# Weaving the norm-statistic matmuls and the token-major transposes of h between the large matmuls on TensorE

A Trainium2 kernel in Tile, reviewed for correctness before it was run.

## The reference

~~~python
import math
import jax, jax.numpy as jnp
from jax import lax
import numpy as np
D_MODEL = 1024
BATCH = 1
SEQ = 512
DEPTH = 2
N_A_LAYERS = DEPTH // 2
N_B_LAYERS = DEPTH - N_A_LAYERS
CHUNK = 128
A_WIDTH = D_MODEL
A_GROUPS = 8
A_GROUP_DIM = A_WIDTH // A_GROUPS
HEAD_DIM = 64
N_Q_HEADS = D_MODEL // HEAD_DIM
N_KV_HEADS = 4
GQA_GROUP = N_Q_HEADS // N_KV_HEADS
WINDOW = 128
BLOCK = 128
D_FF = 2816
CONV_WIDTH = 3
PLE_DIM = 256
EPS = 1e-6
kernel_name = "yoco_gmlp_swa_sink_hybrid"
def _alibi_slopes(n):
    return np.array([2.0 ** (-8.0 * (h + 1) / n) for h in range(n)], dtype=np.float32)
def rmsnorm(x, g):
    xf = x.astype(jnp.float32)
    y = xf * lax.rsqrt(jnp.mean(xf * xf, axis=-1, keepdims=True) + EPS)
    return (y * g.astype(jnp.float32)).astype(x.dtype)
def mixer_a(xn, w_in, g_v, w_s, b_s, w_out):
    B, S, _ = xn.shape
    z = jax.nn.gelu(xn @ w_in)
    u, v = jnp.split(z, 2, axis=-1)
    v = rmsnorm(v, g_v)
    nc = S // CHUNK
    v = v.reshape(B, nc, CHUNK, A_GROUPS, A_GROUP_DIM)
    causal = jnp.tril(jnp.ones((CHUNK, CHUNK), dtype=bool))
    w = jnp.where(causal[None], w_s, jnp.zeros((), w_s.dtype)).astype(v.dtype)
    s = jnp.einsum('hts,bcshd->bcthd', w, v) + b_s.T.astype(v.dtype)[None, None, :, :, None]
    s = s.reshape(B, S, A_WIDTH)
    return (u * s) @ w_out
def shared_kv(h, g, w_kv):
    B, S, _ = h.shape
    nb = S // BLOCK
    kv = rmsnorm(h, g) @ w_kv
    k, v = jnp.split(kv, 2, axis=-1)
    def band(t):
        tb = t.reshape(B, nb, BLOCK, N_KV_HEADS, HEAD_DIM)
        prev = jnp.pad(tb[:, :-1], ((0, 0), (1, 0), (0, 0), (0, 0), (0, 0)))
        return jnp.concatenate([prev, tb], axis=2)
    return band(k), band(v)
def mixer_b(xn, w_q, sinks, w_o, kblk, vblk):
    B, S, _ = xn.shape
    nb = S // BLOCK
    q = (xn @ w_q).reshape(B, nb, BLOCK, N_KV_HEADS, GQA_GROUP, HEAD_DIM)
    scores = jnp.einsum('bnikgd,bnjkd->bnkgij', q.astype(jnp.float32),
                        kblk.astype(jnp.float32)) * (HEAD_DIM ** -0.5)
    i = jnp.arange(BLOCK)[:, None]
    j = jnp.arange(2 * BLOCK)[None, :]
    dist = i + BLOCK - j
    in_band = (dist >= 0) & (dist < WINDOW)
    blk = jnp.arange(nb)[:, None, None]
    valid = in_band[None] & ((blk > 0) | (j[None] >= BLOCK))
    slopes = jnp.asarray(_alibi_slopes(N_Q_HEADS)).reshape(N_KV_HEADS, GQA_GROUP)
    scores = scores - slopes[:, :, None, None] * dist.astype(jnp.float32)
    scores = jnp.where(valid[None, :, None, None], scores, -jnp.inf)
    sink = sinks.astype(jnp.float32).reshape(N_KV_HEADS, GQA_GROUP)[:, :, None, None]
    m = jnp.maximum(jnp.max(scores, axis=-1, keepdims=True), sink)
    e = jnp.exp(scores - m)
    probs = e / (jnp.sum(e, axis=-1, keepdims=True) + jnp.exp(sink - m))
    out = jnp.einsum('bnkgij,bnjkd->bnikgd', probs.astype(vblk.dtype), vblk)
    return out.reshape(B, S, N_Q_HEADS * HEAD_DIM) @ w_o
def conv_ffn(xn, w_up, conv_w, conv_b, w_down):
    S = xn.shape[1]
    h = xn @ w_up
    hp = jnp.pad(h, ((0, 0), (CONV_WIDTH - 1, 0), (0, 0)))
    c = conv_b + sum(hp[:, t:t + S] * conv_w[t] for t in range(CONV_WIDTH))
    g, u = jnp.split(c, 2, axis=-1)
    return (jax.nn.silu(g) * u) @ w_down
def per_layer_embed(h, p_i, g_norm, w_in, w_gate, b_gate):
    gate = jax.nn.sigmoid(rmsnorm(h, g_norm) @ w_gate + b_gate)
    return (p_i @ w_in) * gate
def setup_inputs(seed: int = 0) -> dict:
    key = jax.random.key(seed)
    ks = jax.random.split(key, 26)
    f32 = jnp.float32
    def nrm(k, shape, scale):
        return jax.random.normal(k, shape, f32) * scale
    def gain(k, shape):
        return 1.0 + 0.02 * jax.random.normal(k, shape, f32)
    d = D_MODEL
    return {
        "x": nrm(ks[0], (BATCH, SEQ, d), 1.0),
        "p": nrm(ks[1], (DEPTH, BATCH, SEQ, PLE_DIM), 1.0),
        "norm_mix": gain(ks[2], (DEPTH, d)),
        "norm_ffn": gain(ks[3], (DEPTH, d)),
        "norm_ple": gain(ks[4], (DEPTH, d)),
        "norm_kv": gain(ks[5], (d,)),
        "norm_final": gain(ks[6], (d,)),
        "a_w_in": nrm(ks[7], (N_A_LAYERS, d, 2 * A_WIDTH), d ** -0.5),
        "a_norm_v": gain(ks[8], (N_A_LAYERS, A_WIDTH)),
        "a_w_s": nrm(ks[9], (N_A_LAYERS, A_GROUPS, CHUNK, CHUNK), CHUNK ** -0.5),
        "a_b_s": 1.0 + nrm(ks[10], (N_A_LAYERS, A_GROUPS, CHUNK), 0.02),
        "a_w_out": nrm(ks[11], (N_A_LAYERS, A_WIDTH, d), A_WIDTH ** -0.5),
        "w_kv": nrm(ks[12], (d, 2 * N_KV_HEADS * HEAD_DIM), d ** -0.5),
        "b_w_q": nrm(ks[13], (N_B_LAYERS, d, N_Q_HEADS * HEAD_DIM), d ** -0.5),
        "b_sinks": nrm(ks[14], (N_B_LAYERS, N_Q_HEADS), 0.5),
        "b_w_o": nrm(ks[15], (N_B_LAYERS, N_Q_HEADS * HEAD_DIM, d), (N_Q_HEADS * HEAD_DIM) ** -0.5),
        "f_w_up": nrm(ks[16], (DEPTH, d, 2 * D_FF), d ** -0.5),
        "f_conv_w": nrm(ks[17], (DEPTH, CONV_WIDTH, 2 * D_FF), CONV_WIDTH ** -0.5),
        "f_conv_b": nrm(ks[18], (DEPTH, 2 * D_FF), 0.01),
        "f_w_down": nrm(ks[19], (DEPTH, D_FF, d), D_FF ** -0.5),
        "ple_w_in": nrm(ks[20], (DEPTH, PLE_DIM, d), PLE_DIM ** -0.5),
        "ple_w_gate": nrm(ks[21], (DEPTH, d, d), d ** -0.5),
        "ple_b_gate": nrm(ks[22], (DEPTH, d), 0.01),
    }
def reference(x, p, norm_mix, norm_ffn, norm_ple, norm_kv, norm_final,
              a_w_in, a_norm_v, a_w_s, a_b_s, a_w_out,
              w_kv, b_w_q, b_sinks, b_w_o,
              f_w_up, f_conv_w, f_conv_b, f_w_down,
              ple_w_in, ple_w_gate, ple_b_gate):
    h = x
    kblk = None
    vblk = None
    for i in range(DEPTH):
        xn = rmsnorm(h, norm_mix[i])
        if i < N_A_LAYERS:
            a = i
            h = h + mixer_a(xn, a_w_in[a], a_norm_v[a], a_w_s[a], a_b_s[a], a_w_out[a])
        else:
            b = i - N_A_LAYERS
            h = h + mixer_b(xn, b_w_q[b], b_sinks[b], b_w_o[b], kblk, vblk)
        h = h + conv_ffn(rmsnorm(h, norm_ffn[i]), f_w_up[i], f_conv_w[i], f_conv_b[i], f_w_down[i])
        h = h + per_layer_embed(h, p[i], norm_ple[i], ple_w_in[i], ple_w_gate[i], ple_b_gate[i])
        if i == N_A_LAYERS - 1:
            kblk, vblk = shared_kv(h, norm_kv, w_kv)
    return rmsnorm(h, norm_final)
_drawn_inputs = setup_inputs
def setup_inputs(seed=0):
    import zlib
    import numpy as np
    out = dict(_drawn_inputs(seed))
    spreads = {}
    factors = {'norm_mix': 3.428,
     'norm_ffn': 3.746,
     'norm_ple': 64.0,
     'norm_kv': 8.0,
     'norm_final': 7.486,
     'a_norm_v': 7.98,
     'a_b_s': 5.419,
     'b_sinks': 22.768,
     'f_conv_b': 7.294,
     'ple_b_gate': 64.0}
    for name, (base, spread) in spreads.items():
        noise = np.random.default_rng([zlib.crc32(name.encode()), seed]).standard_normal(out[name].shape)
        drawn = base * np.exp(spread * noise) if base else spread * noise
        out[name] = __import__('jax').numpy.asarray(drawn.astype(out[name].dtype))
    for name, factor in factors.items():
        out[name] = (out[name] * factor).astype(out[name].dtype)
    return out
~~~

## The kernel before

This version passed the check below.

Parts that the change does not touch are left out, as marked.

~~~python
from contextlib import ExitStack
import concourse.bass as bass
import concourse.tile as tile
from concourse import mybir
from concourse._compat import with_exitstack
from concourse.masks import make_identity
F32 = mybir.dt.float32
F32R = mybir.dt.float32r
AF = mybir.ActivationFunctionType
ALU = mybir.AluOpType
P = 128
D = 1024
S = 512
KD = D // P
NC = S // P
FF = 2816
NJ = FF // P
PARTS = [(0, 8), (8, 15), (15, 22)]
SLOTS = 9
N = S // 2
HEADS = 16
HD = 64
GROUPS = 4
GQ = HEADS // GROUPS
EPS = 1e-6
FAR = 1e37
VEC = {}
# ... lines 28 to 35 left out
NVEC = _at
UNIT = 1024
WBUFS = 4
FIRST = [(0, 1), (1, 2), (2, 4), (4, 8)]
IDLE = 12
@with_exitstack
def tile_yoco(ctx: ExitStack, tc: tile.TileContext, t, out: bass.AP, out_b: bass.AP):
    nc = tc.nc
    const = ctx.enter_context(tc.tile_pool(name="const", bufs=1))
    hp = ctx.enter_context(tc.tile_pool(name="hp", bufs=1))
    xp = ctx.enter_context(tc.tile_pool(name="xp", bufs=1))
    ap = ctx.enter_context(tc.tile_pool(name="arena", bufs=1))
    wp = ctx.enter_context(tc.tile_pool(name="wp", bufs=1))
    mp = ctx.enter_context(tc.tile_pool(name="mp", bufs=1))
    tp = ctx.enter_context(tc.tile_pool(name="tp", bufs=2))
    mmp = ctx.enter_context(tc.tile_pool(name="mmp", bufs=8, space=bass.MemoryType.PSUM))
    def psum(name):
        return mmp.tile([P, S], F32, tag="mm", name=name)
    pieces = []
    def plan(ap_, n, cols, own=None):
        if own and len(own) > 1:
            m = n // len(own)
# ... lines 58 to 62 left out
    def plan_cols(w, n_chunks, kk, cols=256, k0=0):
        for c in range(n_chunks):
            plan(w[c, :, k0 * cols : (k0 + kk) * cols], kk * cols, cols)
    def plan_pair(w, k0, k1, own=None):
        a_ = w[:, :, k0 * 256 : k1 * 256].rearrange("c p (k n) -> p k c n", n=256)
        plan(a_, (k1 - k0) * S, S, own)
# ... lines 69 to 86 left out
    plan_ffn(0)
    plan_cols(t["w_gate"][0], 4, KD)
    plan_cols(t["w_kv"][0:1], 1, KD)
    plan_cols(t["w_q"][0:1], 1, KD)
    plan_cols(t["w_kv"][1:2], 1, KD)
    plan_cols(t["w_q"][1:4], 3, KD)
    plan_cols(t["w_o"], 4, KD)
    plan_ffn(1)
    free = [j % SLOTS for j in range(NJ, NJ + 8)]
    for c in range(2):
        for k0 in (0, 4):
            plan_pair(t["w_gate"][1, 2 * c : 2 * c + 2], k0, k0 + 4,
                      [(ap, f"ah{q}", f"al{q}") for q in free[k0 : k0 + 4]] if c else None)
    units = [(i, q, lo, n) for i, p in enumerate(pieces) for q, (lo, n) in enumerate(p[2])]
    raws, ready = {}, {}
    state = {"raw": 0, "unit": 0, "next": 0, "tags": [0, 1, 2], "turn": 0, "pt": 0}
    def load(upto, queue=nc.sync):
        while state["raw"] < min(upto, len(pieces)):
            j = state["raw"]
            a, m = pieces[j][:2]
            tags = state["tags"]
            r = wp.tile([P, 2 * UNIT], F32, tag=f"r{tags[state['turn'] % len(tags)]}", bufs=1, name=f"wraw{j}")
            state["turn"] += 1
            if len(a.shape) == 4:
                for c in range(2):
                    queue.dma_start(r[:, :m].rearrange("p (k c n) -> p k c n", c=2, n=256)[:, :, c], a[:, :, c])
            else:
                queue.dma_start(r[:, :m], a)
            raws[j] = r
            state["raw"] += 1
    def pump(upto):
        while state["unit"] < min(upto, len(units)):
            i, q, lo, n = units[state["unit"]]
            load(i + 1)
            u = state["unit"]
            own = pieces[i][3]
            if own:
                pool, *tags = own[q]
                wh, wl = (pool.tile([P, n], F32R, tag=tg, name=f"own{u}_{tg}") for tg in tags)
            else:
                wh = wp.tile([P, UNIT], F32R, tag="wh", bufs=WBUFS, name=f"wh{u}")
                wl = wp.tile([P, UNIT], F32R, tag="wl", bufs=WBUFS, name=f"wl{u}")
            src = raws[i][:, lo : lo + n]
            if u == 0:
                nc.vector.tensor_copy(wh[:, :n], src)
            else:
                nc.scalar.copy(wh[:, :n], src)
            nc.vector.tensor_sub(wl[:, :n], src, wh[:, :n].bitcast(F32))
            ready[u] = (wh, wl, n)
            state["unit"] += 1
    def take():
        u = state["next"]
        pump(u + 1)
        state["next"] += 1
        return ready.pop(u)
    def chunk(cols, kk, ahead=WBUFS):
        pump(state["next"] + ahead)
        parts = []
        while len(parts) < kk:
            wh, wl, n = take()
            parts += [(wh, wl, j * cols) for j in range(n // cols)]
        assert len(parts) == kk
        return parts
    def mm3(ps, parts, xs, c0, n=P, first=True, last=True):
        for k, ((wh, wl, off), (xh, xl)) in enumerate(zip(parts, xs)):
            a, b = off + c0, off + c0 + n
            st = first and k == 0
            en = last and k == len(parts) - 1
            nc.tensor.matmul(ps, wh[:, a:b], xh, start=st, stop=False)
            nc.tensor.matmul(ps, wh[:, a:b], xl, start=False, stop=False)
            nc.tensor.matmul(ps, wl[:, a:b], xh, start=False, stop=en)
    def mm3t(ps, xs, parts, c0, n, tok, first=True, last=True):
        for k, ((wh, wl, off), (xh, xl)) in enumerate(zip(parts, xs)):
            a, b = off + c0, off + c0 + n
            s = slice(tok * P, (tok + 1) * P)
            st = first and k == 0
            en = last and k == len(parts) - 1
            nc.tensor.matmul(ps, xh[:, s], wh[:, a:b], start=st, stop=False)
            nc.tensor.matmul(ps, xl[:, s], wh[:, a:b], start=False, stop=False)
            nc.tensor.matmul(ps, xh[:, s], wl[:, a:b], start=False, stop=en)
    vec = const.tile([P, NVEC], F32, name="vec")
    def v(name, i):
        c = VEC[name] + i
        return vec[:, c : c + 1]
    h = [hp.tile([P, S], F32, tag=f"h{k}", name=f"h{k}") for k in range(KD)]
    nc.sync.dma_start(vec[:, :KD], t["vec"][:, :KD])
    load(1, nc.scalar)
    for c in range(2):
        nc.sync.dma_start(h[0][:, c * N : (c + 1) * N], t["xT"][0][:, c * N : (c + 1) * N])
    for i, (k0, k1) in enumerate(FIRST[1:]):
        load(i + 2)
        for k in range(k0, k1):
            nc.sync.dma_start(h[k], t["xT"][k])
    nc.sync.dma_start(vec[:, KD:], t["vec"][:, KD:])
    one = const.tile([P, 1], F32, name="one")
    nc.vector.memset(one, 1.0)
    ones = const.tile([P, P], F32R, name="ones")
    nc.vector.tensor_copy(ones, one.to_broadcast([P, P]))
    nc.scalar.activation(const.tile([P, 1], F32, name="warm"), one, AF.Copy, scale=one)
    idle = tp.tile([P, S], F32R, tag="sq", name="idle")
    nc.vector.memset(idle.bitcast(F32), 1.0)
    ps = psum("idle")
    for i in range(IDLE):
        nc.tensor.matmul(ps, idle[:, :P], idle, start=True, stop=True)
    mean = const.tile([P, 1], F32, name="mean")
    nc.vector.memset(mean, 1.0 / D)
    minus_half = const.tile([P, NC], F32, name="minus_half")
    nc.vector.memset(minus_half, -0.5)
    ident = const.tile([P, P], F32, name="ident")
    make_identity(nc, ident)
    def split_scaled(src, g, hi, lo):
        nc.scalar.activation(hi, src, AF.Copy, scale=g)
        nc.vector.scalar_tensor_tensor(lo, src, g, hi.bitcast(F32), op0=ALU.mult, op1=ALU.subtract)
    def split(src, hi, lo):
        nc.scalar.copy(hi, src)
        nc.vector.tensor_sub(lo, src, hi.bitcast(F32))
    def xtiles(pool, pre, tags):
        res = []
        for k in range(KD):
            hi = pool.tile([P, S], F32R, tag=f"{tags}h{k}", name=f"{pre}h{k}")
            lo = pool.tile([P, S], F32R, tag=f"{tags}l{k}", name=f"{pre}l{k}")
            res.append((hi, lo))
        return res
    class Norm:
        def __init__(self, name, gains):
            self.name = name
            self.xs = [(xtiles(pool, f"{name}{i}", tags), g) for i, (pool, tags, g) in enumerate(gains)]
            self.acc = None
        def split(self, k, i):
            xs, g = self.xs[i]
            split_scaled(h[k], g(k), *xs[k])
        def square(self, k, eng=None):
            sq = tp.tile([P, S], F32, tag="sq", name=f"{self.name}sq{k}")
            nc.scalar.activation(sq, h[k], AF.Square)
            if self.acc is None:
                self.acc = sq
            else:
                acc = tp.tile([P, S], F32, tag="acc", name=f"{self.name}acc{k}")
                (eng or nc.gpsimd).tensor_add(acc, self.acc, sq)
                self.acc = acc
        def take(self, k):
            self.split(k, 0)
            self.square(k)
        def begin(self):
            ps = psum(f"{self.name}ms")
            for c in range(NC):
                nc.tensor.matmul(ps[:, c : c + 1], self.acc[:, c * P : (c + 1) * P], mean, start=True, stop=True)
            self.rt = inv_root(ps[:, :NC], self.name)
            return self.rt
        def rstd(self):
            r = tp.tile([P, S], F32, tag="rstd", name=f"{self.name}rstd")
            nc.scalar.copy(r, spread(self.rt, NC, self.name))
            return r
    def inv_root(ms, name, scale=1.0):
        n = ms.shape[1]
        m = const.tile([P, n], F32, tag=f"ms{n}", bufs=2, name=f"{name}m")
        nc.vector.tensor_scalar(m, ms, scale, EPS, op0=ALU.mult, op1=ALU.add)
        r = const.tile([P, n], F32, tag=f"rt{n}", bufs=2, name=f"{name}rt")
        nc.gpsimd.tensor_tensor(r, m, minus_half[:, :n], op=ALU.pow)
        return r
    def spread(r, n, name):
        dh = tp.tile([P, n, P], F32R, tag="acc", name=f"{name}dh")
        dl = tp.tile([P, n, P], F32R, tag="acc", name=f"{name}dl")
        ps = psum(f"{name}sp")[:, : n * P]
        for c in range(n):
            rc = r[:, c : c + 1]
            nc.vector.tensor_scalar_mul(dh[:, c, :], ident, rc)
            nc.vector.scalar_tensor_tensor(dl[:, c, :], ident, rc, dh[:, c, :].bitcast(F32),
                                           op0=ALU.mult, op1=ALU.subtract)
        for d, st, en in ((dh, True, False), (dl, False, True)):
            nc.tensor.matmul(ps, ones, d.rearrange("p a b -> p (a b)"), start=st, stop=en)
        return ps
    def slope(hd):
        return 2.0 ** (-8.0 * (hd + 1) / HEADS)
    def gain(name, l=0):
        return lambda k: v(name, l * KD + k)
    def dense_add(xs, kk, norm):
        for c in range(4):
            parts = chunk(256, kk)
            for j in range(2):
                m = 2 * c + j
                ps = psum(f"d{m}")
                mm3(ps, parts, xs, j * P)
                nc.vector.tensor_add(h[m], h[m], ps)
                if norm is not None:
                    norm.take(m)
    def ffn(l, norm, nxt):
        xs = norm.xs[0][0]
        rstds = []
        def up(j):
            parts = chunk(256, KD)
            pss, cs = [], []
            for s in range(2):
                ps = psum(f"up{j}_{s}")
                mm3(ps, parts, xs, s * P)
                pss.append(ps)
                if j == 0:
                    rstds.append((norm.begin, norm.rstd)[s]())
            for s, ps in enumerate(pss):
                hs = tp.tile([P, S], F32, tag="hs", name=f"hs{j}_{s}")
# ... lines 287 to 289 left out
                c = tp.tile([P, S], F32, tag=f"c{s}", name=f"c{j}_{s}")
# ... lines 291 to 294 left out
            a = tp.tile([P, S], F32, tag="sg", name=f"a{j}")
            nc.scalar.activation(a, cs[0], AF.Silu)
            nc.vector.tensor_mul(a, a, cs[1])
            hi = ap.tile([P, S], F32R, tag=f"ah{j % SLOTS}", name=f"ah{j}")
            lo = ap.tile([P, S], F32R, tag=f"al{j % SLOTS}", name=f"al{j}")
            split(a, hi, lo)
            return hi, lo
        act = [up(0)]
        pe = None
        for i, (j0, j1) in enumerate(PARTS):
            act += [up(j) for j in range(j0 + 1, j1)]
# ... lines 306 to 308 left out
            nact = [] if last else [up(j1)]
            dense_add(act, j1 - j0, nxt if last else None)
            act = nact
        return pe
    def ple_in(l):
        pw = chunk(S, 2)
        px = [(a[:, o : o + S], b[:, o : o + S]) for a, b, o in pw]
        pe = []
        for c in range(2):
            parts = chunk(256, 4)
            for q in range(2):
                pq = mp.tile([P, 2, S], F32, tag=f"m{2 * c + q}", name=f"pe{c}_{q}")
                for j in range(2):
                    ps = psum(f"pin{c}_{q}_{j}")
                    mm3(ps, parts[2 * q : 2 * q + 2], px, j * P)
                    nc.scalar.copy(pq[:, j, :], ps)
                    pe.append(pq[:, j, :])
        return pe
    def ple_in_both():
        pw = chunk(S, 2)
        px = [(a[:, o : o + S], b[:, o : o + S]) for a, b, o in pw]
        first = [(a[:, :N], b[:, :N]) for a, b in px]
        feat, tok = [], []
        for c in range(2):
            parts = chunk(256, 4)
            pf = mp.tile([P, 4, N], F32, tag=f"m{c}", name=f"pef{c}")
            for j in range(4):
                ps = psum(f"pinf{c}_{j}")[:, :N]
                mm3(ps, parts[j // 2 * 2 : j // 2 * 2 + 2], first, j % 2 * P)
                nc.scalar.copy(pf[:, j, :], ps)
                feat.append(pf[:, j, :])
            wh, wl = (x.rearrange("p (q k n) -> p q k n", q=2, k=2) for x in parts[0][:2])
            for i in range(2):
                if c == 0:
                    tok.append(mp.tile([P, D], F32, tag=f"m{2 + i}", name=f"pet{i}"))
                ps = psum(f"pint{c}_{i}")
                s = slice(N + i * P, N + (i + 1) * P)
                for k, (xh, xl) in enumerate(px):
                    nc.tensor.matmul(ps, xh[:, s], wh[:, :, k, :], start=k == 0, stop=False)
                    nc.tensor.matmul(ps, xl[:, s], wh[:, :, k, :], start=False, stop=False)
                    nc.tensor.matmul(ps, xh[:, s], wl[:, :, k, :], start=False, stop=k == 1)
                nc.scalar.copy(tok[i][:, c * S : (c + 1) * S], ps)
        return feat, tok
    def ple(l, norm, nxt, pe):
        xs = norm.xs[0][0]
        rstd, held = None, []
        for c in range(4):
            parts = chunk(256, KD)
            for j in range(2):
                ps = psum(f"gate{c}_{j}")
                mm3(ps, parts, xs, j * P)
                held.append((2 * c + j, ps))
                if c == 0:
                    rstd = (norm.begin, norm.rstd)[j]()
                if c or j:
                    for m, ps in held:
                        z = tp.tile([P, S], F32, tag="hs", name=f"z{m}")
                        nc.vector.tensor_mul(z, ps, rstd)
                        sg = tp.tile([P, S], F32, tag="sg", name=f"gs{m}")
# ... lines 368 to 371 left out
                    held = []
    n0 = Norm("n0", [(xp, "x", gain("norm_mix", 0))])
    xs = n0.xs[0][0]
    vps = [[psum(f"v0_{c}") for c in range(NC)]]
    for k0, k1 in FIRST:
        parts = chunk(S, k1 - k0, ahead=1)
        for k in range(k0, k1):
            if k:
                n0.split(k, 0)
            else:
                for c in range(2):
                    s = slice(c * N, (c + 1) * N)
                    split_scaled(h[0][:, s], v("norm_mix", 0), *(x[:, s] for x in xs[0]))
        for k in range(k0, k1):
            for c in range(NC):
                mm3t(vps[0][c], xs[k : k + 1], parts[k - k0 : k - k0 + 1], 0, S, c, k == 0, k == KD - 1)
    for k in range(KD):
        n0.square(k, nc.vector)
    vps.append([])
    parts = chunk(S, KD)
    for c in range(NC):
        vps[1].append(psum(f"v1_{c}"))
        mm3t(vps[1][c], xs, parts, 0, S, c)
        if c == 0:
            rt = n0.begin()
    near = const.tile([P, P], F32, name="near")
    nc.gpsimd.iota(near, pattern=[[1, P]], base=0, channel_multiplier=-1, allow_small_or_imprecise_dtypes=True)
    back = const.tile([P, P], F32, name="back")
    nc.gpsimd.memset(back, -1.0 * P)
    nc.gpsimd.affine_select(out=back, in_=back, pattern=[[1, P]], compare_op=ALU.is_ge,
                            fill=0.0, base=-1, channel_multiplier=-1)
    far = const.tile([P, P], F32, name="far")
    nc.gpsimd.tensor_add(far, near, back)
    nc.gpsimd.affine_select(out=near, in_=near, pattern=[[-1, P]], compare_op=ALU.is_ge,
                            fill=-FAR, base=0, channel_multiplier=1)
    own = const.tile([P, P], F32, name="own")
    nc.gpsimd.memset(own, 1.0)
    nc.gpsimd.affine_select(out=own, in_=own, pattern=[[-1, P]], compare_op=ALU.is_ge,
                            fill=0.0, base=0, channel_multiplier=1)
    nc.gpsimd.memset(back, 1.0)
    nc.gpsimd.affine_select(out=back, in_=back, pattern=[[-1, P]], compare_op=ALU.is_ge,
                            fill=0.0, base=-1, channel_multiplier=1)
    qscale = const.tile([P, KD], F32, name="qscale")
    for hd in range(HEADS):
        nc.gpsimd.memset(qscale[hd % 2 * HD : (hd % 2 + 1) * HD, hd // 2 : hd // 2 + 1], 1.0 / (8.0 * slope(hd)))
    wsT = mp.tile([P, 8, P], F32, tag="m4", name="wsT")
    nc.sync.dma_start(wsT, t["wsT"])
    bS = mp.tile([P, 8, P], F32, tag="m5", name="bS")
    nc.sync.dma_start(bS.rearrange("p a b -> p (a b)"), t["b_s"].partition_broadcast(P))
    sink = const.tile([P, HEADS], F32, name="sink")
    nc.sync.dma_start(sink, t["sinks"].partition_broadcast(P))
    nsink = const.tile([P, HEADS], F32, name="nsink")
# ... lines 424 to 426 left out
    zv = [mp.tile([P, D], F32, tag=f"m{c}", name=f"zv{c}") for c in range(NC)]
    ssv = const.tile([P, NC, 2], F32, name="ssv")
    for q in range(2):
        for c in range(NC):
            z = zv[c][:, q * S : (q + 1) * S]
            nc.scalar.activation(z, vps[q][c], AF.Gelu_apprx_tanh, scale=rt[:, c : c + 1])
            sq = tp.tile([P, S], F32, tag="sq", name=f"vsq{q}_{c}")
            nc.scalar.activation(sq, z, AF.Square, accum_out=ssv[:, c, q : q + 1])
        if q == 0:
            rstd = n0.rstd()
    sv = const.tile([P, NC], F32, name="sv")
    nc.vector.tensor_reduce(sv, ssv, axis=mybir.AxisListType.X, op=ALU.add)
    rv = inv_root(sv, "v", 1.0 / D)
    for c in range(NC):
        nc.vector.tensor_scalar_mul(zv[c], zv[c], rv[:, c : c + 1])
    us = []
    for c in range(4):
        parts = chunk(256, KD)
        ups = [psum(f"u{c}_{j}") for j in range(2)]
        for j in range(2):
            mm3(ups[j], parts, xs, j * P)
        for j in range(2):
            m = 2 * c + j
            ps = ups[j]
            z = tp.tile([P, S], F32, tag="hs", name=f"uz{m}")
            nc.vector.tensor_mul(z, ps, rstd)
            u = tp.tile([P, S], F32, tag="sg", name=f"u{m}")
            nc.scalar.activation(u, z, AF.Gelu_apprx_tanh)
            sp = psum(f"s{m}")
            for b in range(NC):
                nc.tensor.matmul(sp[:, b * P : (b + 1) * P], zv[b][:, m * P : (m + 1) * P], wsT[:, m, :],
                                 start=True, stop=True)
            s = tp.tile([P, S], F32, tag="c0", name=f"s{m}")
            nc.vector.scalar_tensor_tensor(
                s.rearrange("p (b t) -> p b t", b=NC), sp.rearrange("p (b t) -> p b t", b=NC), v("a_norm_v", m),
                bS[:, m : m + 1, :].to_broadcast([P, NC, P]), op0=ALU.mult, op1=ALU.add)
            nc.vector.tensor_mul(u, u, s)
            hi = ap.tile([P, S], F32R, tag=f"ah{m}", name=f"ush{m}")
            lo = ap.tile([P, S], F32R, tag=f"al{m}", name=f"usl{m}")
# ... lines 466 to 469 left out
    dram = ctx.enter_context(tc.tile_pool(name="dram", bufs=1, space=bass.MemoryType.DRAM))
    lines = dram.tile([KD, 2, P], F32, name="lines")
    turned = const.tile([KD, 2, P], F32, name="turned")
    ps = psum("turned")
    for i, (name, l) in enumerate((("ple_b_gate", 1), ("norm_final", 0))):
        c0 = VEC[name] + l * KD
        nc.tensor.transpose(ps[:KD, i * P : (i + 1) * P], vec[:, c0 : c0 + KD], ident)
    nc.vector.tensor_copy(turned, ps[:KD, : 2 * P].rearrange("m (i p) -> m i p", i=2))
    nc.sync.dma_start(lines, turned)
    npl = Norm("np0", [(xp, "x", gain("norm_ple", 0))])
    pe = ffn(0, nf, npl)
    nm = Norm("n1", [(ap, "a", gain("norm_kv")), (xp, "x", gain("norm_mix", 1))])
    ple(0, npl, nm, pe)
    xkv, xq = nm.xs[0][0], nm.xs[1][0]
    at = ctx.enter_context(tc.tile_pool(name="at", bufs=1))
    kh = [mp.tile([P, 2, S], F32R, tag=f"m{j}", name=f"kh{j}") for j in range(2)]
    kl = [mp.tile([P, 2, S], F32R, tag=f"m{2 + j}", name=f"kl{j}") for j in range(2)]
    sides = [slice(0, HD), slice(HD, P)]
    parts = chunk(256, KD)
    kps = [psum(f"k{j}") for j in range(2)]
    for k0, k1 in ((0, 6), (6, KD)):
        for j in range(2):
            mm3(kps[j], parts[k0:k1], xkv[k0:k1], j * P, first=k0 == 0, last=k1 == KD)
    for k in range(KD):
        nm.split(k, 1)
    rt = nm.begin()
    state["tags"] = [0, 1]
    parts = chunk(256, KD)
    qps = [psum(f"q0_{j}") for j in range(2)]
    mm3(qps[0], parts, xq, 0)
    rstd = nm.rstd()
    mm3(qps[1], parts, xq, P)
    for j in range(2):
        kf = tp.tile([P, S], F32, tag="acc", name=f"kf{j}")
        nc.vector.tensor_mul(kf, kps[j], rstd)
        for e in range(2):
            nc.scalar.copy(kh[j][sides[e], e, :], kf[sides[e], :])
            nc.sync.dma_start(kh[j][sides[1 - e], e, :].bitcast(F32), kh[j][sides[e], e, :].bitcast(F32))
        for e in range(2):
            nc.vector.tensor_sub(kl[j][sides[e], e, :], kf[sides[e], :], kh[j][sides[e], e, :].bitcast(F32))
            nc.sync.dma_start(kl[j][sides[1 - e], e, :].bitcast(F32), kl[j][sides[e], e, :].bitcast(F32))
    def queries(ps, g, j):
        qf = tp.tile([P, S], F32, tag="sq", name=f"qf{g}_{j}")
        m = 2 * g + j
        nc.vector.scalar_tensor_tensor(qf, ps, qscale[:, m : m + 1], rstd, op0=ALU.mult, op1=ALU.mult)
        res = [tp.tile([P, S], F32R, tag=("hs", "sg", "c0", "c1")[2 * j + e], name=f"q{g}_{j}_{e}")
               for e in range(2)]
        if g == 0:
            for e, q in enumerate(res):
                me, it = sides[e], sides[1 - e]
                nc.scalar.copy(q[me, :], qf[me, :])
                nc.vector.tensor_sub(q[it, :], qf[me, :], q[me, :].bitcast(F32))
            return res
        hi = tp.tile([P, S], F32, tag="acc", name=f"qhi{g}_{j}")
        nc.scalar.copy(hi.bitcast(F32R), qf)
        nc.vector.tensor_sub(qf.bitcast(F32R), qf, hi)
        for e, q in enumerate(res):
            me, it = sides[e], sides[1 - e]
            nc.sync.dma_start(q[me, :].bitcast(F32), hi[me, :])
            nc.sync.dma_start(q[it, :].bitcast(F32), qf[me, :])
        return res
    qs = {0: []}
    for j in range(2):
        qs[0] += queries(qps[j], 0, j)
    VW = (NC * GROUPS * 2 + 1) * HD
    vt = [wp.tile([P, VW], F32R, tag="r2", bufs=1, name="vth"), at.tile([P, VW], F32R, tag="vtl", name="vtl")]
    for x in vt:
        nc.gpsimd.memset(x[:, : VW - HD].rearrange("p (b w) -> p b w", w=2 * HD)[:, :, :HD].bitcast(F32), 0.0)
        nc.gpsimd.memset(x[:, VW - HD :].bitcast(F32), 0.0)
    nrt = const.tile([P, NC], F32, name="nrt")
    nc.vector.tensor_scalar_mul(nrt, rt, -1.0)
    prs = mp.tile([P, 2, GQ, P + 1], F32, tag="m4", name="prs")
    EW = ((NC - 1) * 2 + 1) * HD
    diffs, vdt = [], {}
    def differences():
        for g in range(GROUPS):
            if g < GROUPS - 1:
                diffs.append([ap.tile([P, EW], F32R, tag=f"a{x}{5 + g}", name=f"diff{x}{g}") for x in "hl"])
            else:
                lastd = mp.tile([P, 2, EW], F32R, tag="m5", name="lastd")
# ... lines 550 to 553 left out
        for g in range(GROUPS):
            for c in range(1, NC):
                dh, dl = (x[:, (2 * c - 1) * HD : 2 * c * HD] for x in diffs[g])
                src = vdt[c][:, g * HD : (g + 1) * HD]
                nc.gpsimd.tensor_copy(dh, src)
                nc.gpsimd.tensor_sub(dl, src, dh.bitcast(F32))
    box = {}
    def values(c):
        if c == 0:
            box["v"] = chunk(256, KD)
        ps = psum(f"vv{c}")
        mm3t(ps[:, :256], xkv, box["v"], 0, 256, c)
        pg = ps[:, :256].rearrange("p (g d) -> p g d", g=GROUPS)
        vh, vl = (x[:, : VW - HD].rearrange("p (c g w) -> p c g w", c=NC, g=GROUPS)[:, c, :, HD:] for x in vt)
        nc.scalar.activation(vh, pg, AF.Copy, scale=rt[:, c : c + 1])
        nc.vector.scalar_tensor_tensor(vl, pg, rt[:, c : c + 1], vh.bitcast(F32),
                                       op0=ALU.mult, op1=ALU.subtract)
        if c:
            d = vdt[c] = tp.tile([P, 2 * P], F32, tag="rstd" if c == 3 else "acc", name=f"vd{c}")
            dg = d.rearrange("p (g d) -> p g d", g=GROUPS)
            fh, fl = (x[:, : VW - HD].rearrange("p (c g w) -> p c g w", c=NC, g=GROUPS)[:, c - 1, :, HD:] for x in vt)
            nc.vector.scalar_tensor_tensor(dg, pg, nrt[:, c : c + 1], fh.bitcast(F32), op0=ALU.mult, op1=ALU.add)
            nc.vector.tensor_add(dg, dg, fl.bitcast(F32))
    def project(g, j, k0, k1):
        if j == 0 and k0 == 0:
            box["q"] = chunk(256, KD, ahead=2)
            qs[g] = []
        if k0 == 0:
# ... lines 582 to 617 left out
    o2 = [[ap.tile([P, S], F32R, tag=f"a{x}{m}", name=f"o{x}{m}") for x in "hl"] for m in range(KD)]
# ... lines 619 to 622 left out
    def scores(i):
# ... lines 624 to 628 left out
        neg = at.tile([P, GQ], F32, tag="neg", bufs=2, name=f"neg{i}")
# ... lines 630 to 644 left out
        sm = at.tile([P, GQ], F32, tag="sm", bufs=2, name=f"sm{i}")
# ... lines 646 to 649 left out
    def weights(i):
        pr, sm = live[i]
        ds = at.tile([P, GQ], F32, tag="ds", bufs=2, name=f"ds{i}")
# ... lines 653 to 660 left out
    def pair(name):
        q = state["pt"] = (state["pt"] + 1) % 3
        if q == 2:
            return [ap.tile([P, S], F32R, tag=f"a{x}{SLOTS - 1}", name=f"{name}{x}") for x in "hl"]
        return [pts4[:, 2 * q, :], pts4[:, 2 * q + 1, :]]
    def turn(i):
        g, n = steps[i]
        pr = live[i]
# ... lines 669 to 683 left out
    def mix(i):
        g, n = steps[i]
        pts = live.pop(i)
        ps = psum(f"pv{i}")[:, : 2 * P]
        todo = []
        for b, halves in enumerate(pts):
# ... lines 690 to 694 left out
        for j, (lhs, rhs) in enumerate(todo):
            nc.tensor.matmul(ps, lhs, rhs, start=j == 0, stop=j == len(todo) - 1)
        cols = slice(n * P, (n + 1) * P)
        for b in range(2):
            oh, ol = o2[2 * g + b]
            src = ps[:, b * P : (b + 1) * P]
            nc.scalar.copy(oh[:, cols], src)
            nc.vector.tensor_sub(ol[:, cols], src, oh[:, cols].bitcast(F32))
    last = len(steps)
    fill(-1)
    state["tags"] = [0]
    pts4 = wp.tile([P, 4, S], F32R, tag="r1", bufs=1, name="pts4")
    for i in range(last + 2):
# ... lines 708 to 713 left out
        if 0 <= i - 1 < last:
            with tc.high_priority():
                turn(i - 1)
        if i < last:
            with tc.high_priority():
                weights(i)
    state["tags"] = [0, 1, 2]
    nf = Norm("nf1", [(xp, "x", gain("norm_ffn", 1))])
    for c in range(4):
        for m in (2 * c, 2 * c + 1):
            merge(m, box.get(f"k{m}", 0), KD)
            nc.vector.tensor_add(h[m], h[m], box[f"o{m}"])
            nf.take(m)
    npl = Norm("np1", [(xp, "x", gain("norm_ple", 1))])
    pef, pet = ffn(1, nf, npl)
    xs = npl.xs[0][0]
    half = slice(0, N)
    first = [(a[:, half], b[:, half]) for a, b in xs]
    facc = {}
    def gated(m, ps):
        z = tp.tile([P, N], F32, tag="hs", name=f"z{m}")
        nc.vector.tensor_mul(z, ps, rstd[:, half])
        sg = tp.tile([P, N], F32, tag="sg", name=f"gs{m}")
        nc.scalar.activation(sg, z, AF.Sigmoid, bias=v("ple_b_gate", KD + m))
        nc.vector.tensor_mul(sg, sg, pef[m])
        hm = h[m][:, half]
        nc.vector.tensor_add(hm, hm, sg)
        sq = tp.tile([P, N], F32, tag="sq", name=f"fsq{m}")
        nc.scalar.activation(sq, hm, AF.Square)
        if m == 0:
            facc[0] = sq
        else:
            a = tp.tile([P, N], F32, tag="c0", name=f"facc{m}")
            nc.gpsimd.tensor_add(a, facc[0], sq)
            facc[0] = a
    parts = chunk(S, KD)
    pss = [psum(f"gate{m}")[:, :N] for m in range(4)]
    for m in range(4):
        mm3(pss[m], parts[:6], first[:6], m * P, last=False)
    for m in range(4):
        mm3(pss[m], parts[6:], first[6:], m * P, first=False)
        if m == 0:
            rt = npl.begin()
    rstd = npl.rstd()
    for m in range(4):
        gated(m, pss[m])
    turned_h = at.tile([P, VW], F32, tag="vtl", name="hT")
    hT = [[turned_h[:, (2 * i + q) * S : (2 * i + q + 1) * S] for q in range(2)] for i in range(2)]
    for i in range(2):
        for q in range(2):
            ps = psum(f"ht{i}_{q}")
            for m in range(4):
                nc.tensor.transpose(ps[:, m * P : (m + 1) * P], h[4 * q + m][:, N + i * P : N + (i + 1) * P], ident)
            nc.scalar.copy(hT[i][q], ps)
    parts2 = chunk(S, KD, ahead=2 * WBUFS)
    for m in range(4):
        ps = psum(f"gate{4 + m}")[:, :N]
        mm3(ps, parts2, first, m * P)
        gated(4 + m, ps)
    brow, grow = (mp.tile([P, D], F32, tag=tag, name=f"row_{tag}") for tag in ("m4", "m5"))
    for i, r in enumerate((brow, grow)):
        nc.sync.dma_start(r.rearrange("p (m q) -> p m q", m=KD), lines[:, i, :].partition_broadcast(P))
    ssq = const.tile([P, 2, 4], F32, name="ssq")
    total = const.tile([P, 2], F32, name="total")
    rfin = const.tile([P, 2], F32, name="rfin")
    yt = [wp.tile([P, D], F32, tag=f"r{1 + i}", bufs=1, name=f"yt{i}") for i in range(2)]
    cuts = [[(0, 512), (512, 512)], [(0, 512), (512, 256), (768, 256)]]
    def gate_t(i, n):
        c0, w = cuts[i][n]
        ps = psum(f"gt{i}_{n}")[:, :w]
        mm3t(ps, xs, parts2 if c0 >= S else parts, c0 % S, w, 2 + i)
        return ps
    def gated_t(i, n, ps):
        c0, w = cuts[i][n]
        end = i == 1 and n == len(cuts[i]) - 1
        z = tp.tile([P, w], F32, tag="hs", name=f"zt{i}_{n}")
        nc.vector.scalar_tensor_tensor(z, ps, rt[:, 2 + i : 3 + i], brow[:, c0 : c0 + w], op0=ALU.mult, op1=ALU.add)
        sg = tp.tile([P, w], F32, tag="sg", name=f"st{i}_{n}")
        nc.scalar.activation(sg, z, AF.Sigmoid)
        nc.vector.tensor_mul(sg, sg, pet[i][:, c0 : c0 + w])
        hm = hT[i][c0 // S][:, c0 % S : c0 % S + w]
        nc.vector.tensor_add(hm, hm, sg)
        sq = tp.tile([P, w], F32, tag="sq", name=f"sqt{i}_{n}")
        nc.scalar.activation(sq, hm, AF.Square, accum_out=ssq[:, i, n : n + 1])
        if not end:
            nc.gpsimd.tensor_mul(yt[i][:, c0 : c0 + w], hm, grow[:, c0 : c0 + w])
        if end:
            nc.vector.tensor_mul(yt[i][:, c0 : c0 + w], hm, grow[:, c0 : c0 + w])
    def final_t(i):
        n = len(cuts[i])
        nc.vector.tensor_reduce(total[:, i : i + 1], ssq[:, i, :n], axis=mybir.AxisListType.X, op=ALU.add)
        r = inv_root(total[:, i : i + 1], f"fin{1 + i}", 1.0 / D)
        for q, (c0, c1) in enumerate(((0, 384), (384, D))):
            y = yt[i][:, c0:c1]
# ... lines 808 to 812 left out
    def final_root():
        ps = psum("fms")
        for c in range(N // P):
            nc.tensor.matmul(ps[:, c : c + 1], facc[0][:, c * P : (c + 1) * P], mean, start=True, stop=True)
        return inv_root(ps[:, : N // P], "fin0")
    def final(root):
        r = spread(root, N // P, "fin0")
        y = wp.tile([P, KD, N], F32, tag="r0", bufs=1, name="y")
# ... lines 821 to 834 left out
def _layout(inputs):
    import numpy as np
    a = {k: np.asarray(x) for k, x in inputs.items()}
    def rows(w):
        return w.reshape(w.shape[0] // P, P, w.shape[1]).transpose(1, 0, 2)
    def cols(w, n=256):
        r = rows(w)
        return r.reshape(P, r.shape[1], -1, n).transpose(2, 0, 1, 3).reshape(w.shape[1] // n, P, -1)
    def per_feature(x):
        return x.reshape(-1, P).T
    o = {}
    o["xT"] = a["x"][0].T.reshape(KD, P, S)
# ... lines 847 to 870 left out
def kernel(**inputs):
# ... lines 872 to 876 left out
    for name, a in _layout(inputs).items():
        arrays[f"in_{name}"] = a
        args[name] = nc.dram_tensor(f"in_{name}", a.shape, mybir.dt.from_np(a.dtype), kind="ExternalInput").ap()
    out = nc.dram_tensor("out_0", (KD, P, S // 2), F32, kind="ExternalOutput").ap()
    out_b = nc.dram_tensor("out_1", (NC // 2, P, D), F32, kind="ExternalOutput").ap()
# ... lines 882 to 887 left out
~~~

## The change

The small fp32 matmuls with which `Norm.begin` finishes a mean square, and the sixteen transposes that turn the second half of `h`, no longer run as blocks of their own. `begin` queues the small matmuls in `state["between"]`, and the last phase adds the transposes there after `npl.begin()`. A new wrapper `product` issues one after each large matmul of `mm3` and `mm3t`, and pins the sequence on TensorE with NoSync edges. In the last phase the first gate product of the second column chunk also moves ahead of `npl.rstd()`, so that TensorE has work while the root is computed.

~~~diff
--- before.py
+++ after.py
@@ -98,9 +98,9 @@
             plan_pair(t["w_gate"][1, 2 * c : 2 * c + 2], k0, k0 + 4,
                       [(ap, f"ah{q}", f"al{q}") for q in free[k0 : k0 + 4]] if c else None)
     units = [(i, q, lo, n) for i, p in enumerate(pieces) for q, (lo, n) in enumerate(p[2])]
     raws, ready = {}, {}
-    state = {"raw": 0, "unit": 0, "next": 0, "tags": [0, 1, 2], "turn": 0, "pt": 0}
+    state = {"raw": 0, "unit": 0, "next": 0, "tags": [0, 1, 2], "turn": 0, "pt": 0, "between": [], "put": None}
     def load(upto, queue=nc.sync):
         while state["raw"] < min(upto, len(pieces)):
             j = state["raw"]
             a, m = pieces[j][:2]
@@ -146,25 +146,38 @@
             wh, wl, n = take()
             parts += [(wh, wl, j * cols) for j in range(n // cols)]
         assert len(parts) == kk
         return parts
+    def behind(ins, front):
+        tc.add_manual_dep(ins.ins, front.ins.name,
+                          mybir.DependencyInfo(mybir.DependencyClass.NoSync, mybir.DependencyReason.DATA),
+                          reason="woven")
+    def product(*args, **flags):
+        ins = nc.tensor.matmul(*args, **flags)
+        if state["put"] is not None:
+            behind(ins, state["put"])
+            state["put"] = None
+        if state["between"]:
+            small = state["between"].pop(0)()
+            behind(small, ins)
+            state["put"] = small
     def mm3(ps, parts, xs, c0, n=P, first=True, last=True):
         for k, ((wh, wl, off), (xh, xl)) in enumerate(zip(parts, xs)):
             a, b = off + c0, off + c0 + n
             st = first and k == 0
             en = last and k == len(parts) - 1
-            nc.tensor.matmul(ps, wh[:, a:b], xh, start=st, stop=False)
-            nc.tensor.matmul(ps, wh[:, a:b], xl, start=False, stop=False)
-            nc.tensor.matmul(ps, wl[:, a:b], xh, start=False, stop=en)
+            product(ps, wh[:, a:b], xh, start=st, stop=False)
+            product(ps, wh[:, a:b], xl, start=False, stop=False)
+            product(ps, wl[:, a:b], xh, start=False, stop=en)
     def mm3t(ps, xs, parts, c0, n, tok, first=True, last=True):
         for k, ((wh, wl, off), (xh, xl)) in enumerate(zip(parts, xs)):
             a, b = off + c0, off + c0 + n
             s = slice(tok * P, (tok + 1) * P)
             st = first and k == 0
             en = last and k == len(parts) - 1
-            nc.tensor.matmul(ps, xh[:, s], wh[:, a:b], start=st, stop=False)
-            nc.tensor.matmul(ps, xl[:, s], wh[:, a:b], start=False, stop=False)
-            nc.tensor.matmul(ps, xh[:, s], wl[:, a:b], start=False, stop=en)
+            product(ps, xh[:, s], wh[:, a:b], start=st, stop=False)
+            product(ps, xl[:, s], wh[:, a:b], start=False, stop=False)
+            product(ps, xh[:, s], wl[:, a:b], start=False, stop=en)
     vec = const.tile([P, NVEC], F32, name="vec")
     def v(name, i):
         c = VEC[name] + i
         return vec[:, c : c + 1]
@@ -228,12 +241,15 @@
             self.split(k, 0)
             self.square(k)
         def begin(self):
             ps = psum(f"{self.name}ms")
-            for c in range(NC):
-                nc.tensor.matmul(ps[:, c : c + 1], self.acc[:, c * P : (c + 1) * P], mean, start=True, stop=True)
-            self.rt = inv_root(ps[:, :NC], self.name)
-            return self.rt
+            def one(c):
+                ins = nc.tensor.matmul(ps[:, c : c + 1], self.acc[:, c * P : (c + 1) * P], mean,
+                                       start=True, stop=True)
+                if c == NC - 1:
+                    self.rt = inv_root(ps[:, :NC], self.name)
+                return ins
+            state["between"] += [lambda c=c: one(c) for c in range(NC)]
         def rstd(self):
             r = tp.tile([P, S], F32, tag="rstd", name=f"{self.name}rstd")
             nc.scalar.copy(r, spread(self.rt, NC, self.name))
             return r
@@ -392,9 +408,10 @@
     for c in range(NC):
         vps[1].append(psum(f"v1_{c}"))
         mm3t(vps[1][c], xs, parts, 0, S, c)
         if c == 0:
-            rt = n0.begin()
+            n0.begin()
+    rt = n0.rt
     near = const.tile([P, P], F32, name="near")
     nc.gpsimd.iota(near, pattern=[[1, P]], base=0, channel_multiplier=-1, allow_small_or_imprecise_dtypes=True)
     back = const.tile([P, P], F32, name="back")
     nc.gpsimd.memset(back, -1.0 * P)
@@ -491,13 +508,14 @@
         for j in range(2):
             mm3(kps[j], parts[k0:k1], xkv[k0:k1], j * P, first=k0 == 0, last=k1 == KD)
     for k in range(KD):
         nm.split(k, 1)
-    rt = nm.begin()
+    nm.begin()
     state["tags"] = [0, 1]
     parts = chunk(256, KD)
     qps = [psum(f"q0_{j}") for j in range(2)]
     mm3(qps[0], parts, xq, 0)
+    rt = nm.rt
     rstd = nm.rstd()
     mm3(qps[1], parts, xq, P)
     for j in range(2):
         kf = tp.tile([P, S], F32, tag="acc", name=f"kf{j}")
@@ -749,25 +767,34 @@
     parts = chunk(S, KD)
     pss = [psum(f"gate{m}")[:, :N] for m in range(4)]
     for m in range(4):
         mm3(pss[m], parts[:6], first[:6], m * P, last=False)
+    turned_h = at.tile([P, VW], F32, tag="vtl", name="hT")
+    hT = [[turned_h[:, (2 * i + q) * S : (2 * i + q + 1) * S] for q in range(2)] for i in range(2)]
+    box = {}
+    def turn_h(i, q, m):
+        if m == 0:
+            box["ht"] = psum(f"ht{i}_{q}")
+        ins = nc.tensor.transpose(box["ht"][:, m * P : (m + 1) * P], h[4 * q + m][:, N + i * P : N + (i + 1) * P],
+                                  ident)
+        if m == 3:
+            nc.scalar.copy(hT[i][q], box["ht"])
+        return ins
     for m in range(4):
         mm3(pss[m], parts[6:], first[6:], m * P, first=False)
         if m == 0:
-            rt = npl.begin()
+            npl.begin()
+            state["between"] += [lambda a=a: turn_h(*a) for a in
+                                 ((i, q, m_) for i in range(2) for q in range(2) for m_ in range(4))]
+    rt = npl.rt
+    parts2 = chunk(S, KD, ahead=2 * WBUFS)
+    ps = psum("gate4")[:, :N]
+    mm3(ps, parts2, first, 0)
     rstd = npl.rstd()
     for m in range(4):
         gated(m, pss[m])
-    turned_h = at.tile([P, VW], F32, tag="vtl", name="hT")
-    hT = [[turned_h[:, (2 * i + q) * S : (2 * i + q + 1) * S] for q in range(2)] for i in range(2)]
-    for i in range(2):
-        for q in range(2):
-            ps = psum(f"ht{i}_{q}")
-            for m in range(4):
-                nc.tensor.transpose(ps[:, m * P : (m + 1) * P], h[4 * q + m][:, N + i * P : N + (i + 1) * P], ident)
-            nc.scalar.copy(hT[i][q], ps)
-    parts2 = chunk(S, KD, ahead=2 * WBUFS)
-    for m in range(4):
+    gated(4, ps)
+    for m in range(1, 4):
         ps = psum(f"gate{4 + m}")[:, :N]
         mm3(ps, parts2, first, m * P)
         gated(4 + m, ps)
     brow, grow = (mp.tile([P, D], F32, tag=tag, name=f"row_{tag}") for tag in ("m4", "m5"))
~~~

## The check

The check is the build for the chip, then a run in the instruction-level simulator with its race detector on. The run must end, and the outputs must be finite and agree with the reference within bounds. The ways it can end:

A. it passes
B. a data race: two accesses to the same memory (SBUF, PSUM or DRAM) that nothing orders, a PSUM bank conflict among them
C. a semaphore race: a wait that different increments can meet, or an increment or clear that is not ordered with a wait and can change what the wait sees
D. deadlock or hang: instructions wait on each other for ever, whether the build finds the cycle, the simulator stops, or the run times out
E. NaN or inf turns up in an output or on the way
F. wrong values: finite, but they differ from the reference by more than the check allows
G. a read of memory that was never written or still holds another tile's data, or an access out of bounds
H. the build refuses the kernel: no space, an operand or instruction that the hardware rules do not allow, or a check of the builder such as low-precision accumulation
I. the chip stops the program with an error

## The review, before the run

**Is the queue drained before its result is read?** `begin` now returns None, and `self.rt` exists only after the fourth small matmul is issued.
- n0: `n0.begin()` follows the first `mm3t` of `vps[1]`. The next `mm3t` issues 8 × 3 = 24 products, so all four smalls run before `rt = n0.rt`.
- `ffn` and `ple`: `(norm.begin, norm.rstd)[s]()` has a whole 24-product `mm3` between the two calls. The None left in `rstds[0]` replaces a [P, 4] root that could not have been the [P, S] multiplier, so the omitted lines should read only the second entry. In `ple` the held tiles are processed only under `if c or j`, after `rstd` is real.
- nm: `mm3(qps[0], ...)` gives 24 products before `rt = nm.rt`.
- np1: the queue holds 4 + 16 = 20 entries. `parts[6:]` has two entries, so m = 1..3 give 18 products, which covers the four statistics and 14 transposes. `gate4` gives 24 more and takes the last two. `hT` is complete before `gated_t` uses it.

**Closures.** `lambda c=c` and `lambda a=a` bind early. `one` is local to `begin`, so the const tile `one` is untouched. `self.acc` is read late, but no square is added to that Norm in between. The next tiles with tag "acc" come from `spread`, traced after the smalls. Rebinding `box` comes after the last visible use of its old contents.

**Edge direction.** `behind(ins, front)` passes the later instruction as the first argument and the earlier one by name. That is the same sense as an edge from the later instruction to the one it follows. Every edge agrees with trace order, so with the data edges there is no cycle. Both ends are on TensorE, so NoSync is enough for an ordering wish. No data hazard rests on these edges, and Tile still tracks the real ones.

**PSUM slots (least trust).** There are eight slots under tag "mm". In the last phase the order of first writes is gate0–3, np1ms, ht0_0, ht0_1, ht1_0, ht1_1, gate4, np1sp. gate0–3 stay held until `gated`, which needs `rstd`, hence np1sp.
- ht1_1 is the ninth tile. It needs one release among np1ms (after the `tensor_scalar` in `inv_root`), ht0_0, ht0_1 and ht1_0 (after `nc.scalar.copy`). All of these depend only on earlier instructions.
- By np1sp the unavoidable holdings are gate0–3, gate4 and np1sp, which is six.
- A strict ring would give ht1_1 the slot of gate0 and lock up, but slots come from a free pool.
- n0: v0 ×4, v1_0, v1_1, ms, v1_2, v1_3 is nine tiles. ms is read during v1_1's products, so v1_3 gets its slot.

**Accumulation.** Small matmuls and transposes now fall inside open groups. The Trainium skill's "PSUM — Partial Sum Buffer" limits a first matmul's clear to its own 2 KiB bank. Each `psum()` tile is [128, 512] fp32, exactly one bank, so the gate sums keep their written bits. The columns of ms and the four blocks of ht never accumulate, so their repeated clears are harmless.

**h.** Transposes read columns N..S, while `gated` writes columns 0..N. They now precede `gated`, and the ranges are disjoint. The adds of `ffn(1)` that finish `h` are tracked writes traced earlier.

**SBUF.** `turned_h` keeps tag "vtl" and its size, 2112 ≥ 2048 columns. The old `vtl` was last read in `mix`. The earlier `parts2` goes into its own arena tiles, whose previous tenants were read by the last `dense_add`. `parts` keeps the four wh/wl slots. No tag grows. The "rt4" order is unchanged, and np1's root stays live for `gated_t`.

**gate4.** `ps` is not overwritten between its `mm3` and `gated(4, ps)`, because `spread` has its own local. `gated` runs for 0–3, 4, then 5–7, so `facc` sums in the same order. The arithmetic is identical to the passing version.

**Builder.** `ins.ins`, the value returned by `transpose` and the `tc.add_manual_dep` call in `behind` are the new API assumptions.

Chances: A 0.87, B 0.02, C 0.01, D 0.04, E 0.005, F 0.015, G 0.01, H 0.025, I 0.005.

Forecast: A

## The result

The version passed the check. It also gave the right result on a Trainium2 chip.

## Which parts matter

Each of these was run through the same check:

- the change without its part at lines 164 to 235 (from `nc.tensor.matmul(ps, xh[:, s], wh[:, a:b], start=st, stop=False)`) of the kernel before: passed the check

## Why

**A deferred root is never read too early.** `begin` no longer returns a root. `self.rt` is set inside `one` when `c == NC - 1`, and `Norm.__init__` does not set it. A read before the fourth small matmul would therefore stop the Python trace, not give a stale number.

Each reader comes after enough products:
- `rt = n0.rt` follows the `mm3t` calls for `v1_1` to `v1_3`, each of 8 × 3 = 24 products.
- `rt = nm.rt` follows `mm3(qps[0], parts, xq, 0)`, 24 products.
- In `ffn` and `ple`, a full `mm3` separates the two calls picked by `[s]` and `[j]`.
- In `ple`, the None returned for `j == 0` is replaced by `norm.rstd` before `if c or j` lets anything use it.

Putting `rt = npl.rt` straight after `npl.begin()` would have broken the build (not run).

**The twenty-entry queue empties.** Four statistics and sixteen transposes are queued after gate 0. Gates 1 to 3 over `parts[6:]` give 3 × 2 × 3 = 18 products. The last two transposes go out behind the first two products of `gate4`. The copy at `m == 3` fills each `hT` quarter before `gated_t` uses it.

**PSUM slots suffice.** First writes run gate0 to gate3, `np1ms`, `ht0_0`, `ht0_1`, `ht1_0`, `ht1_1`, `gate4`, `np1sp`. `ht1_1` is the ninth tile for `bufs=8`. The gate slots cannot be released before `rstd`, which comes later in the code. But `np1ms` is released by the `tensor_scalar` in `inv_root`, and `ht0_0` by `nc.scalar.copy(hT[i][q], box["ht"])`. Both depend only on earlier work. Holding all four `ht` tiles until copies that depend on `gate4` would have filled the eight slots with them and gate0 to gate3, and left `gate4` without one (not run).

**The open sums survive.** The small matmuls start groups of their own while a gate group is open. The Trainium skill's page "PSUM — Partial Sum Buffer" states that a first matmul clears the written bits only of the bank it writes. `psum` always takes `[P, S]` in fp32, exactly 2 KiB per partition, so every tile has its own bank. A small tile in the bank of an open gate sum would have cleared that sum's bits and lost its partial sums (not run).

**Closures and `h`.** `lambda c=c` and `lambda a=a` fix the arguments. Without them every queued call in `begin` would use the last column, and the root would read columns never written (not run). The transposes read columns from N up, while `gated` writes `h[m][:, half]`, columns below N.

**The edges.** `behind(ins, front)` names the later instruction first. In `gate4` successive products accumulate into one bank and are already ordered. Edges of the opposite sense would run from one product through the transpose back against that order and close a cycle (not run). The pass therefore supports the direction used.

**The run with a part left out.** It restored plain matmuls in `mm3t` and let `begin` issue its statistics at once. The transposes were still woven through `mm3`. It passed, so correctness does not need the statistics to be woven. The `mm3t` lines of that part could not go alone: queued statistics with a plain `mm3t` would leave `n0.rt` unset (not run).

**Not settled.** No run removed the edges, so whether the interleaving depends on them is unknown. No timing is shown. The lines left out, among them those of `ffn` that use `rstds`, are vouched for only by the pass and the chip result.

## On a chip

The version also gave the right result on a Trainium2 chip, so correctness there rests on a stated result. The skill's PSUM page says that the state an earlier kernel left in the written-bits of PSUM persists; the visible groups begin with `start=True`. Whether the weaving saves time rests on nothing shown.

## The review in hindsight

The forecast was right. The deciding steps were the product counts ("18 products, which covers the four statistics and 14 transposes") and the slot count, which found the ninth tile and named the releases it could use. The point on closures and the one-bank argument closed two further ways for the change to go wrong.

One detail is loose. The review says that the previous tenants of the `parts2` arena tiles "were read by the last `dense_add`". `free` gives slots 4, 5, 6, 7, 8, 0, 1, 2. The tenants of slots 4 and 5 are activations 13 and 14, which `PARTS` puts in the second group, so an earlier `dense_add` read them. The conclusion stands.

The edge direction was argued from the order of the arguments alone. The ordered accumulation in `gate4` gives a firmer test: reversed edges would make a cycle there.

## What to carry to other kernels

When work is put in a queue and issued from inside another routine, count the calls of that routine between filling the queue and the first use of the result, at every site. Then list the first writes of the PSUM tiles in the new order, and for each tile past the slot count find a release that depends only on earlier code. For small matmuls placed inside an open accumulation group, check that they write another bank, since a first matmul clears the written bits across its whole bank on the quadrants it writes. Check also that queued closures bind their loop values early.
